# A change to a kernel

A Trainium2 kernel in Tile for eight cores. Each change is traced through the code before it is run; then its result is given, and at the end why.

## The inputs

From the reference program:

~~~python
D_MODEL = 2048
BATCH = 1
SEQ = 1024
DEPTH = 1
N_META = 16
MIX_WIDTH = D_MODEL
CONV_HEADS = 8
CONV_CH = MIX_WIDTH // 2
CONV_K = 31
POOL_WINDOWS = (2, 4, 8, 16)
POOL_GROUPS = len(POOL_WINDOWS)
POOL_CH = MIX_WIDTH - CONV_CH
POOL_GROUP_CH = POOL_CH // POOL_GROUPS
IN_COLS = 2 * CONV_CH + POOL_CH
N_EXPERT_GROUPS = 4
EXPERTS_PER_GROUP = 8
N_EXPERTS = N_EXPERT_GROUPS * EXPERTS_PER_GROUP
TOP_K = 2
EXPERT_HIDDEN = D_MODEL // 4
EXPERT_BLOCK = 128
DEEPNORM_ALPHA = (2.0 * DEPTH) ** 0.25
DEEPNORM_BETA = (8.0 * DEPTH) ** -0.25
LN_EPS = 1e-5
kernel_name = "hymba_conformer_pool_hmoe_deepnorm"
_first_inputs = setup_float32
_narrow_inputs = setup_float32
~~~

The reference program's inputs, by name, type and shape, before any split over the cores:

~~~text
x: bfloat16 [1, 1024, 2048]
meta_tokens: bfloat16 [16, 2048]
ln_in_g: bfloat16 [2048]
ln_in_b: bfloat16 [2048]
w_in: bfloat16 [1, 2048, 3072]
b_in: bfloat16 [1, 3072]
conv_w: bfloat16 [1, 31, 1, 1024]
conv_b: bfloat16 [1, 1024]
conv_ln_g: bfloat16 [1, 1024]
conv_ln_b: bfloat16 [1, 1024]
pool_w: bfloat16 [1, 4, 256, 256]
pool_b: bfloat16 [1, 4, 256]
pool_scale: bfloat16 [1, 1024]
w_out: bfloat16 [1, 2048, 2048]
b_out: bfloat16 [1, 2048]
ln_mix_g: bfloat16 [1, 2048]
ln_mix_b: bfloat16 [1, 2048]
router_group_w: bfloat16 [1, 2048, 4]
router_group_b: bfloat16 [1, 4]
router_expert_w: bfloat16 [1, 2048, 32]
router_expert_b: bfloat16 [1, 32]
w_gate: bfloat16 [1, 32, 2048, 512]
w_up: bfloat16 [1, 32, 2048, 512]
w_down: bfloat16 [1, 32, 512, 2048]
ln_ffn_g: bfloat16 [1, 2048]
ln_ffn_b: bfloat16 [1, 2048]
~~~

## The kernel

This version passes the check below. Parts that the changes do not touch are left out, as marked.

~~~python
import concourse.bass as bass
import concourse.tile as tile
from concourse import mybir
BF = mybir.dt.bfloat16
F32 = mybir.dt.float32
I32 = mybir.dt.int32
U32 = mybir.dt.uint32
ACT = mybir.ActivationFunctionType
ALU = mybir.AluOpType
GROUPS = [list(range(8))]
ALPHA = 2.0 ** 0.25
EPS = 1e-5
HALO = 30
NT = 512 + HALO
ND = 9
def input_shard_spec():
    cg = ("core_b", "hbm")
    return {
        "conv_w": (None, None, None, cg),
        "conv_b": (None, cg),
        "pool_w": (None, cg, None, None),
        "pool_b": (None, cg, None),
        "pool_scale": (None, cg),
    }
def bcast(ap, axis, n):
    v = ap.unsqueeze(axis)
    shape = list(v.shape)
    shape[axis] = n
    return v.to_broadcast(shape)
def kernel(tc, ins, outs):
# ... lines 31 to 35 left out
    dram = tc.tile_pool(name="dram", bufs=1, space=bass.MemoryType.DRAM)
    arena_p = tc.tile_pool(name="arena", bufs=1)
    keep_p = tc.tile_pool(name="keep", bufs=1)
    with dram as dr, arena_p as arena, keep_p as keep:
        K = 1024
        def at(shape, dt, name, off):
            return arena.tile(shape, dt, name=name, offset=off)
        hall = dr.tile([1024, 2048], BF, name="hall")
        part = [dr.tile([1024, 1024], BF, name=f"part{i}") for i in range(2)]
        ET = mybir.EngineType
        def after(inst, first, sync=True):
            cls = mybir.DependencyClass.Sync if sync else mybir.DependencyClass.NoSync
            tc.add_manual_dep(inst.ins, first.ins.name, mybir.DependencyInfo(cls, mybir.DependencyReason.DATA), reason="kernel order")
# ... lines 49 to 55 left out
        w_in = at([128, 3, 16, 256], BF, "w_in", 80 * K)
        def load_w_in():
            for j in (2, 1, 0):
                for q in range(2):
                    nc.sync.dma_start(
                        out=w_in[:, j, q * 8:(q + 1) * 8, :],
                        in_=ins["w_in"][0, q * 1024:(q + 1) * 1024, bass.ds(cg * 256 + j * 1024, 256)].rearrange("(k p) c -> p k c", p=128),
                    )
        S = {}
        def slot(i):
            S[i] = at([128, 8192], BF, f"slot{i}", 16 * i * K)
        def load(nm, e, i, dep=None):
            k = 4 if nm == "w_down" else 16
            v = S[i][:].rearrange("p (k f) -> p k f", k=k)
            hk = k // 2
            src = ins[nm][0, bass.ds(pid + 8 * e, 1)].rearrange("o (k p) f -> p (o k) f", p=128)
            for z in range(2):
                dma = nc.sync.dma_start(out=v[:, z * hk:(z + 1) * hk, :], in_=src[:, z * hk:(z + 1) * hk, :])
                if dep is not None:
                    after(dma, dep)
            return v
        wg, wu, wd = [None] * 4, [None] * 4, [None] * 4
        ident = keep.tile([128, 128], BF, name="ident")
        nc.gpsimd.memset(ident[:], 1.0)
        nc.gpsimd.affine_select(out=ident[:], in_=ident[:], pattern=[[1, 128]], compare_op=ALU.is_equal, fill=0.0, base=0, channel_multiplier=-1)
        identf = keep.tile([128, 128], F32, name="identf")
        nc.vector.tensor_copy(identf[:], ident[:])
        ones = keep.tile([128, 128], BF, name="ones")
        nc.vector.memset(ones[:], 1.0)
        upper = keep.tile([128, 128], BF, name="upper")
        nc.gpsimd.affine_select(out=upper[:], in_=ones[:], pattern=[[1, 128]], compare_op=ALU.is_gt, fill=0.0, base=0, channel_multiplier=-1)
        mhalf = keep.tile([128, 1], F32, name="mhalf")
        nc.vector.memset(mhalf[:], -0.5)
        it256 = keep.tile([128, 256], BF, name="it256")
        nc.gpsimd.iota(it256[:], pattern=[[1, 256]], base=0, channel_multiplier=0, allow_small_or_imprecise_dtypes=True)
        itx = keep.tile([128, 32], F32, name="itx")
        nc.gpsimd.iota(itx[:].rearrange("p (a b) -> p a b", a=8), pattern=[[1, 8], [8, 4]], base=0, channel_multiplier=0, allow_small_or_imprecise_dtypes=True)
        iR = keep.tile([128, 8], F32, name="iR")
        nc.gpsimd.iota(iR[:], pattern=[[1, 8]], base=0, channel_multiplier=0, allow_small_or_imprecise_dtypes=True)
        iP = keep.tile([128, 1], F32, name="iP")
        nc.gpsimd.iota(iP[:], pattern=[[0, 1]], base=0, channel_multiplier=1, allow_small_or_imprecise_dtypes=True)
        tab = keep.tile([128, 8], F32, name="tab")
# ... lines 98 to 100 left out
        tab2 = keep.tile([128, 8], F32, name="tab2")
        nc.vector.memset(tab2[:, 0:4], 0.0)
        nc.vector.memset(tab2[:, 4:8], 1.0)
        invw = keep.tile([128, 1], F32, name="invw")
        nc.vector.tensor_copy(invw[:], tab[:, bass.ds(pid, 1)])
        mpad = keep.tile([128, 1], F32, name="mpad")
        nc.vector.tensor_copy(mpad[:], tab2[:, bass.ds(pid, 1)])
        h1 = keep.tile([128, 2048], BF, name="h1")
        pows = []
        def rstd_of(pool, var, n, tag):
            r = pool.tile([128, 1], F32, name="rstd" + tag)
            t = pool.tile([128, 1], F32, name="vare" + tag)
            nc.vector.tensor_scalar(out=t[:n], in0=var, scalar1=EPS, scalar2=None, op0=ALU.add)
            pows.append(nc.gpsimd.tensor_tensor(out=r[:n], in0=t[:n], in1=mhalf[:n, 0:1], op=ALU.pow))
            return r
        def ln_stats(pool, src, n, tag):
            st = pool.tile([128, 4, 6], F32, name="st" + tag)
            for c in range(4):
                nc.vector.bn_stats(out=st[:n, c, :], in_=src[:n, c * 512:(c + 1) * 512])
            mv = pool.tile([128, 2], F32, name="mv" + tag)
            nc.vector.bn_aggr(out=mv[:n], in_=st[:n])
            return mv, rstd_of(pool, mv[:n, 1:2], n, tag)
        def ln_stats_act(pool, src, junk, tag):
            s12 = pool.tile([128, 2], F32, name="s12" + tag)
            nc.scalar.activation(junk, src[:], ACT.Identity, accum_out=s12[:, 0:1])
            nc.scalar.activation(junk, src[:], ACT.Square, accum_out=s12[:, 1:2])
            mv = pool.tile([128, 2], F32, name="mv" + tag)
            nc.vector.tensor_scalar(out=mv[:], in0=s12[:], scalar1=1.0 / 2048, scalar2=None, op0=ALU.mult)
            m2 = pool.tile([128, 1], F32, name="m2" + tag)
            nc.vector.tensor_mul(m2[:], mv[:, 0:1], mv[:, 0:1])
            nc.vector.tensor_tensor(out=mv[:, 1:2], in0=mv[:, 1:2], in1=m2[:], op=ALU.subtract)
            nc.vector.tensor_scalar(out=mv[:, 1:2], in0=mv[:, 1:2], scalar1=0.0, scalar2=None, op0=ALU.max)
            return mv, rstd_of(pool, mv[:, 1:2], 128, tag)
        with tc.tile_pool(name="pa", bufs=1) as pa:
            rows = pa.tile([64, 128], BF, name="rows")
            nc.vector.memset(rows[:], 0.0)
            r0 = 0
            vec = {}
            def addrows(name, ap, n):
                nonlocal r0
                nc.sync.dma_start(out=rows[r0:r0 + n, :], in_=ap.rearrange("(n p) -> n p", p=128))
                vec[name] = r0
                r0 += n
# ... lines 144 to 154 left out
            cw = pa.tile([32, 256], BF, name="cw")
            nc.sync.dma_start(out=cw[0:31, :], in_=ins["conv_w"][0, :, 0, :])
            pw = pa.tile([128, 2, 256], BF, name="pw")
            nc.sync.dma_start(out=pw[:], in_=ins["pool_w"][0, 0].rearrange("(k p) e -> p k e", p=128))
            load_w_in()
            vr = keep.tile([8, 2048], BF, name="vr")
            for i, ap in enumerate((ins["ln_in_g"][:].unsqueeze(0), ins["ln_in_b"][:].unsqueeze(0), ins["b_out"][0:1, :], ins["ln_mix_g"][0:1, :],
                                    ins["ln_mix_b"][0:1, :], ins["ln_ffn_g"][0:1, :], ins["ln_ffn_b"][0:1, :])):
                nc.sync.dma_start(out=vr[i:i + 1, :], in_=ap)
            nc.sync.dma_start(out=vr[7:8, :], in_=ins["ln_ffn_b"][0:1, :])
# ... lines 165 to 167 left out
            sel = pa.tile([8, 9, 128], BF, name="sel")
            self_ = keep.tile([8, 2, 128], BF, name="self_")
# ... lines 170 to 180 left out
            cols = keep.tile([128, 64], F32, name="cols")
            cwT = pa.tile([128, 2, 32], BF, name="cwT")
            cwTf = pa.tile([128, 2, 32], F32, name="cwTf")
            psA = tc.tile_pool(name="psA", bufs=2, space=bass.MemoryType.PSUM)
            with psA as ps:
# ... lines 186 to 195 left out
                tp0 = ps.tile([128, 64], BF, name="tp0", tag="tp")
                nc.tensor.transpose(tp0[:], rows[:], ident[:64, :64])
                nc.vector.tensor_copy(cols[:], tp0[:])
                for ct in range(2):
                    tp1 = ps.tile([128, 32], BF, name="tp1", tag="tp")
                    nc.tensor.transpose(tp1[:, :31], cw[:31, ct * 128:(ct + 1) * 128], ident[:31, :31])
                    nc.vector.tensor_copy(cwT[:, ct, :31], tp1[:, :31])
                    nc.vector.tensor_copy(cwTf[:, ct, :31], cwT[:, ct, :31])
                def col(name, i=0):
                    return cols[:, vec[name] + i:vec[name] + i + 1]
                pbs = pa.tile([128, 2], F32, name="pbs")
                nc.vector.tensor_mul(pbs[:], cols[:, vec["pb"]:vec["pb"] + 2], cols[:, vec["ps"]:vec["ps"] + 2])
                hT = at([128, 16, NT], BF, "hT", 104 * K)
                for kt in range(16):
                    tp = ps.tile([128, NT], BF, name="tpx", tag="tp")
# ... lines 211 to 230 left out
                for n in range(4):
                    sl = slice(n * 512, (n + 1) * 512)
                    pb_ = ps.tile([128, 512], F32, name="pbc", tag="c")
                    nc.tensor.matmul(pb_[:], lhsT=sel[:, 0, :], rhs=vr[:, sl], start=True, stop=True)
                    nc.vector.scalar_tensor_tensor(out=res[:, sl], in0=res[:, sl], scalar=ALPHA, in1=pb_[:], op0=ALU.mult, op1=ALU.mult)
                zt = at([128, 2048], BF, "zt", 140 * K)
                nc.gpsimd.memset(zt[:], 0.0)
                zparts = [(hp, a) for hp in part for a in range(4)]
                def zero(k):
                    for hp, a in zparts[:k]:
                        nc.sync.dma_start(out=hp[a * 256:(a + 1) * 256, :].rearrange("(p a) d -> p (a d)", p=128), in_=zt[:])
                    del zparts[:k]
                wo = [None] * 4
                def load_wo(q, off, dep=None):
                    wo[q] = at([128, 4, 2048], BF, f"wo{q}", off * K)
                    for z in range(2):
                        dma = nc.sync.dma_start(out=wo[q][:, 2 * z:2 * z + 2, :], in_=ins["w_out"][0, q * 512 + z * 256:q * 512 + (z + 1) * 256, :].rearrange("(k p) c -> p k c", p=128))
                        if dep is not None:
                            after(dma, dep)
                load_wo(2, 64)
                zero(3)
                NH = NT // 2
                def proj(j, ct):
                    p = ps.tile([128, 2, 512], F32, name="pj", tag="big")
                    for s in range(2):
                        for kt in range(16):
                            nc.tensor.matmul(p[:, s, :NH], lhsT=w_in[:, j, kt, ct * 128:(ct + 1) * 128],
                                             rhs=hT[:, kt, s * NH:(s + 1) * NH], start=(kt == 0), stop=(kt == 15))
                    return p
                send = pa.tile([128, 8, 4, 64], BF, name="send")
                d = pa.tile([128, 2, 512], BF, name="d")
                onesf = pa.tile([128, NT], BF, name="onesf")
                nc.vector.memset(onesf[:], 1.0)
                wwin = 2 << cg
                for ct in range(2):
                    pu = proj(2, ct)
                    u = pa.tile([128, NT], F32, name="u")
                    nc.scalar.activation(u[:].rearrange("p (a b) -> p a b", a=2), pu[:, :, :NH], ACT.Identity, bias=col("bu", ct))
                    cs = pa.tile([128, NT + 1], F32, name="cs")
                    nc.vector.memset(cs[:, 0:1], 0.0)
                    nc.vector.tensor_tensor_scan(out=cs[:, 1:NT + 1], data0=onesf[:], data1=u[:], initial=0.0, op0=ALU.mult, op1=ALU.add)
                    win = pa.tile([128, 512], F32, name="win", tag="t2a")
# ... lines 273 to 275 left out
                for ct in range(2):
                    pg = proj(1, ct)
                    sig = pa.tile([128, 2, NH], BF, name="sig")
                    nc.scalar.activation(sig[:], pg[:, :, :NH], ACT.Sigmoid, bias=col("bg", ct))
                    pv = proj(0, ct)
                    v = pa.tile([128, NT], BF, name=f"v{ct}")
                    nc.vector.scalar_tensor_tensor(out=v[:].rearrange("p (a b) -> p a b", a=2), in0=pv[:, :, :NH], scalar=col("ba", ct), in1=sig[:], op0=ALU.add, op1=ALU.mult)
                    nc.vector.tensor_scalar(out=v[:, 0:14], in0=v[:, 0:14], scalar1=mpad[:], scalar2=None, op0=ALU.mult)
                    acc = pa.tile([128, 512], F32, name=f"acc{ct}", tag=f"t2{ct}")
# ... lines 285 to 289 left out
                dm = pa.tile([1, 8], F32, name="dm")
                nc.scalar.activation(dm[:, 0:1], sig[0:1, 0, 0:1], ACT.Sqrt)
                for et in range(2):
                    pp = ps.tile([128, 512], F32, name="pp", tag="c")
# ... lines 294 to 296 left out
                for ct in range(2):
                    pc = ps.tile([128, 512], F32, name="pc", tag="c")
                    for k in range(ND, 31):
                        nc.tensor.matmul(pc[:], lhsT=diag[:, ct, k - ND, :], rhs=vt[ct][:, k:k + 512], start=(k == ND), stop=(k == 30))
                    cadd = nc.vector.tensor_tensor(out=send[:, :, ct, :], in0=pc[:].rearrange("p (s t) -> p s t", s=8), in1=accs[ct][:].rearrange("p (s t) -> p s t", s=8), op=ALU.add)
            load_wo(3, 80)
            load_wo(0, 96)
            zero(1)
            rw = pa.tile([128, 16, 36], BF, name="rw")
            with nc.allow_non_contiguous_dma("router weights"):
                nc.sync.dma_start(out=rw[:, :, 0:4], in_=ins["router_group_w"][0].rearrange("(k p) g -> p k g", p=128))
            nc.sync.dma_start(out=rw[:, :, 4:36], in_=ins["router_expert_w"][0].rearrange("(k p) g -> p k g", p=128))
            rb = pa.tile([128, 36], BF, name="rb")
            nc.sync.dma_start(out=rb[:, 0:4], in_=ins["router_group_b"][0:1, :].to_broadcast([128, 4]))
            nc.sync.dma_start(out=rb[:, 4:36], in_=ins["router_expert_b"][0:1, :].to_broadcast([128, 32]))
            recv = pa.tile([128, 8, 4, 64], BF, name="recv")
            with tc.collective(replica_groups=GROUPS, shared_outs=[recv[:]], sems=1) as cc:
                (s0,) = cc.sems
                inc = cc.remote_dma_broadcast_einops(recv[:], send[:], remote_sem=s0, rearrange="R p S c t -> S p R c t")
                cc.wait_inc(s0, inc, acquire=[recv[:]])
            psB = tc.tile_pool(name="psB", bufs=1, space=bass.MemoryType.PSUM, reuse_waits="tile")
            with psB as ps:
                mixg = at([128, 2048], BF, "mixg", 144 * K)
                mixb = at([128, 2048], BF, "mixb", 148 * K)
                pm = [ps.tile([128, 512], F32, name=f"pm{n}") for n in range(4)]
                for n in range(4):
                    sl = slice(n * 512, (n + 1) * 512)
                    for i, dst in ((3, mixg), (4, mixb)):
                        pb_ = ps.tile([128, 512], F32, name="pbv", tag="s", bufs=2)
# ... lines 326 to 329 left out
                sq = pa.tile([128, 8, 128], BF, name="sq", tag="t21")
                rv = recv[:].rearrange("p r c t -> p r (c t)")
                nc.vector.tensor_mul(sq[:], rv[:, :, 0:128], rv[:, :, 0:128])
                yp = pa.tile([128, 4, 2, 2, 64], BF, name="yp", tag="t2a")
                rh = recv[:].rearrange("p (h g) c t -> p h g c t", h=2)
                got = nc.vector.tensor_copy(yp[:, :, :, 0, :], rh[:, 0, :, 2:4, :])
                nc.scalar.copy(yp[:, :, :, 1, :], rh[:, 1, :, 2:4, :])
                load_wo(1, 112, got)
                pst = ps.tile([128, 2, 128], F32, name="pst", tag="s", bufs=2)
# ... lines 339 to 342 left out
                mu = pa.tile([128, 128], F32, name="mu")
                nc.vector.tensor_scalar(out=mu[:], in0=pst[:, 0, :], scalar1=1.0 / 1024, scalar2=None, op0=ALU.mult)
                musq = pa.tile([128, 128], F32, name="musq", tag="m128")
                nc.vector.tensor_mul(musq[:], mu[:], mu[:])
                var = pa.tile([128, 128], F32, name="var")
                nc.vector.scalar_tensor_tensor(out=var[:], in0=pst[:, 1, :], scalar=1.0 / 1024, in1=musq[:], op0=ALU.mult, op1=ALU.subtract)
                nc.vector.tensor_scalar(out=var[:], in0=var[:], scalar1=0.0, scalar2=EPS, op0=ALU.max, op1=ALU.add)
                rsd = pa.tile([128, 128], F32, name="rsd", tag="m128")
# ... lines 351 to 360 left out
                yc = pa.tile([128, 8, 2, 64], BF, name="yc", tag="t20")
# ... lines 362 to 371 left out
                zero(4)
# ... lines 373 to 375 left out
                st = pa.tile([128, 4, 6], F32, name="stm")
# ... lines 377 to 382 left out
                mvm = pa.tile([128, 2], F32, name="mvm")
                nc.vector.bn_aggr(out=mvm[:], in_=st[:])
                rsm = rstd_of(pa, mvm[:, 1:2], 128, "m")
                nmm = pa.tile([128, 1], F32, name="nmm")
                nc.vector.scalar_tensor_tensor(out=nmm[:], in0=mvm[:, 0:1], scalar=-1.0, in1=rsm[:], op0=ALU.mult, op1=ALU.mult)
                nc.scalar.activation(res[:, 1536:2048], res[:, 1536:2048], ACT.Identity, bias=nmm[:], scale=rsm[:])
                h1T = at([128, 16, 128], BF, "h1T", 136 * K)
                def ag_send(cc, sem, q):
                    hv = hall[:, q * 1024:(q + 1) * 1024]
                    return cc.remote_dma_broadcast_einops(hv, h1[:, q * 1024:(q + 1) * 1024], remote_sem=sem, repeat="R p f -> S (R p) f")
                hvs = [hall[:, q * 1024:(q + 1) * 1024] for q in range(2)]
                for q in range(2):
# ... lines 395 to 402 left out
                    if q == 0:
                        with tc.collective(replica_groups=GROUPS, shared_outs=[hvs[0]], sems=1) as cc:
                            inc = ag_send(cc, cc.sems[0], 0)
                            cc.wait_inc(cc.sems[0], inc, acquire=[hvs[0]])
                    tq = ps.tile([128, 8, 128], BF, name="tq", bufs=2)
                    for k in range(8):
# ... lines 409 to 411 left out
                plg = ps.tile([128, 36], F32, name="plg", tag="s", bufs=2)
                for kt in range(16):
                    nc.tensor.matmul(plg[:], lhsT=h1T[:, kt, :], rhs=rw[:, kt, :], start=(kt == 0), stop=(kt == 15))
                lg = pa.tile([128, 40], F32, name="lg")
# ... lines 416 to 418 left out
                gm = pa.tile([128, 8], F32, name="gm")
                gi = pa.tile([128, 8], U32, name="gi")
                nc.vector.max(out=gm[:], in_=lg[:, 0:8])
                nc.vector.max_index(out=gi[:], in_max=gm[:], in_values=lg[:, 0:8])
                gif = pa.tile([128, 1], F32, name="gif")
                nc.vector.tensor_copy(gif[:], gi[:, 0:1])
                pen = pa.tile([128, 4], F32, name="pen")
                nc.vector.tensor_scalar(out=pen[:], in0=iR[:, 0:4], scalar1=gif[:], scalar2=-1e30, op0=ALU.not_equal, op1=ALU.mult)
                em = pa.tile([128, 4, 8], F32, name="em")
                nc.vector.tensor_tensor(out=em[:], in0=lg[:, 8:40].rearrange("p (a b) -> p a b", a=4), in1=bcast(pen[:], 2, 8), op=ALU.add)
                emf = em[:].rearrange("p a b -> p (a b)")
                et8 = pa.tile([128, 8], F32, name="et8")
                ei8 = pa.tile([128, 8], U32, name="ei8")
                nc.vector.max(out=et8[:], in_=emf)
                nc.vector.max_index(out=ei8[:], in_max=et8[:], in_values=emf)
                ef = pa.tile([128, 2], F32, name="ef")
                nc.vector.tensor_copy(ef[:], ei8[:, 0:2])
                ngm = pa.tile([128, 2], F32, name="ngm")
                nc.vector.tensor_scalar(out=ngm[:, 0:1], in0=gm[:, 0:1], scalar1=-1.0, scalar2=None, op0=ALU.mult)
                nc.vector.tensor_scalar(out=ngm[:, 1:2], in0=et8[:, 0:1], scalar1=-1.0, scalar2=None, op0=ALU.mult)
                eg = pa.tile([128, 4], F32, name="eg")
                gs = pa.tile([128, 1], F32, name="gs")
                nc.scalar.activation(eg[:], lg[:, 0:4], ACT.Exp, bias=ngm[:, 0:1], accum_out=gs[:])
                p2 = pa.tile([128, 1], F32, name="p2")
                nc.scalar.activation(p2[:], et8[:, 1:2], ACT.Exp, bias=ngm[:, 1:2])
                den = pa.tile([128, 1], F32, name="den")
                nc.vector.scalar_tensor_tensor(out=den[:], in0=p2[:], scalar=1.0, in1=gs[:], op0=ALU.add, op1=ALU.mult)
                g12 = pa.tile([128, 2], F32, name="g12")
                nc.vector.reciprocal(g12[:, 0:1], den[:])
                nc.vector.tensor_mul(g12[:, 1:2], g12[:, 0:1], p2[:])
                G = pa.tile([128, 32], F32, name="G")
                G2 = pa.tile([128, 32], F32, name="G2")
# ... lines 451 to 453 left out
                pgt = ps.tile([32, 128], F32, name="pgt", tag="s", bufs=2)
                nc.tensor.transpose(pgt[:], G[:], identf[:])
                GT = pa.tile([32, 128], F32, name="GT")
                nc.vector.tensor_copy(GT[:], pgt[:])
                nc.scalar.activation(dm[:, 2:3], p2[0:1, :], ACT.Silu, scale=0.0)
                GrT = keep.tile([32, 128], F32, name="GrT")
                with tc.collective(replica_groups=GROUPS, shared_outs=[hvs[1], GrT[:]], sems=2) as cc:
                    s2, s1 = cc.sems
                    inc2 = cc.remote_dma_broadcast_einops(GrT[:], GT[:], remote_sem=s2, rearrange="R (S e) t -> S (R e) t", sizes={"e": 4})
                    inc1 = ag_send(cc, s1, 1)
                    cc.wait_inc(s2, inc2, acquire=[GrT[:]])
                    cc.wait_inc(s1, inc1, acquire=[hvs[1]])
        with tc.tile_pool(name="pb", bufs=1, reuse_waits="tile") as pb, tc.tile_pool(name="psC", bufs=1, space=bass.MemoryType.PSUM, reuse_waits="tile") as ps:
            for i in (6, 7, 8):
                slot(i)
            def small(shape, name, dt=F32):
                return keep.tile(shape, dt, name=name)
            pgr = ps.tile([128, 8, 4], F32, name="pgr", tag="tp", bufs=2)
# ... lines 472 to 476 left out
            ppx = ps.tile([128, 2, 8, 4], F32, name="ppx", tag="tp", bufs=2)
# ... lines 478 to 504 left out
            xT = [pb.tile([128, 16, 256], BF, name=f"xT{e}") if e < 2 else at([128, 16, 256], BF, f"xT{e}", (128 + 8 * e) * K) for e in range(4)]
            hb = pb.tile([128, 4, 4, 256], BF, name="hb")
            rf = small([1, 2, 4], "rf")
            ri = small([1, 2, 4], "ri", I32)
            def counts():
                nc.vector.tensor_scalar(out=rf[:, 0, :], in0=cnt[:], scalar1=1.0, scalar2=256.0, op0=ALU.max, op1=ALU.min)
                nc.vector.tensor_scalar(out=rf[:, 1, :], in0=cnt[:], scalar1=128.0, scalar2=511.0, op0=ALU.is_gt, op1=ALU.mult)
                nc.vector.tensor_scalar(out=rf[:, 1, :], in0=rf[:, 1, :], scalar1=1.0, scalar2=None, op0=ALU.add)
                nc.vector.tensor_copy(ri[:], rf[:])
            def index_set(tag):
                return {"g": small([128, 4, 2], "gidx" + tag, U32), "s": small([128, 4, 2], "sidx" + tag, U32), "w": small([128, 4, 2], "gate" + tag),
                        "ix": small([128, 4, 2, 5], "ix" + tag), "t": small([128, 4, 2], "tok" + tag), "i": small([128, 4, 2], "inv" + tag), "sc": ([], [])}
            def onehot(e):
                return xT[2 + e // 2][:].rearrange("p (z r) c -> p z r c", z=2)[:, e % 2]
            def index(e, p_, d_):
                oh = onehot(e)
                for r in range(8):
                    nc.vector.tensor_scalar(out=oh[:, r, :], in0=it256[:], scalar1=p_[:, r, e:e + 1], scalar2=None, op0=ALU.is_equal)
                pix = ps.tile([128, 2, 8], F32, name="pix", tag="tp", bufs=2)
                for b in range(2):
                    for r in range(8):
                        nc.tensor.matmul(pix[:, b, 0:5], lhsT=oh[:, r, b * 128:(b + 1) * 128], rhs=vals[:, r, :], start=(r == 0), stop=(r == 7))
                ix, tok, inv = d_["ix"], d_["t"], d_["i"]
                nc.vector.tensor_copy(ix[:, e], pix[:, :, 0:5])
                nc.vector.scalar_tensor_tensor(out=tok[:, e], in0=ix[:, e, :, 1], scalar=128.0, in1=ix[:, e, :, 0], op0=ALU.mult, op1=ALU.add)
                nc.vector.tensor_copy(d_["g"][:, e, :], tok[:, e])
                nc.vector.tensor_scalar(out=inv[:, e], in0=ix[:, e, :, 4], scalar1=-4096.0, scalar2=4096.0, op0=ALU.mult, op1=ALU.add)
                nc.vector.tensor_tensor(out=d_["s"][:, e, :], in0=tok[:, e], in1=inv[:, e], op=ALU.add)
                nc.vector.tensor_tensor(out=d_["w"][:, e, :], in0=ix[:, e, :, 2], in1=ix[:, e, :, 3], op=ALU.add)
            def gather(e, b, d_, xg):
                return nc.gpsimd.indirect_dma_start(out=xg, out_offset=None, in_=hall[:, :], in_offset=bass.IndirectOffsetOnAxis(ap=d_["g"][:, e, b:b + 1], axis=0))
            def turn(e, b, xg):
                for q in range(2):
                    tq = ps.tile([128, 8, 128], BF, name="tq2", tag="tp", bufs=2)
                    for k in range(8):
                        kt = q * 8 + k
                        nc.tensor.transpose(tq[:, k, :], xg[:, kt * 128:(kt + 1) * 128], ident[:])
                    if q:
                        nc.scalar.copy(xT[e][:, q * 8:(q + 1) * 8, b * 128:(b + 1) * 128], tq[:])
                    else:
                        nc.vector.tensor_copy(xT[e][:, q * 8:(q + 1) * 8, b * 128:(b + 1) * 128], tq[:])
            def load_counts():
                sh, sh2 = [], []
                _, ns = nc.values_load_multi_w_load_instructions(ri[0:1, 0, :], engines=[ET.PE], min_val=1, max_val=256, skip_runtime_bounds_check_because="clamped to 1..256 above")
                _, n2s = nc.values_load_multi_w_load_instructions(ri[0:1, 1, :], engines=[ET.PE, ET.DVE, ET.Activation], min_val=1, max_val=512, skip_runtime_bounds_check_because="1 or 512 by construction")
                for e in range(4):
                    r = nc.tensor.shape_register(e)
                    nc.tensor.move_shape([r], [[(1, ns[e])]])
                    sh.append(r)
                    regs = []
                    for eng in (nc.tensor, nc.vector, nc.scalar):
                        r = eng.shape_register(4 + e)
                        eng.move_shape([r], [[(1, n2s[e])]])
                        regs.append(r)
                    sh2.append(regs)
                return sh, sh2
            def gate_up(e, sh):
                for m2 in range(2):
                    pp = []
                    for wx in (wg[e], wu[e]):
                        p = ps.tile([128, 2, 256], F32, name="pgu", tag="mm", bufs=6)
# ... lines 566 to 573 left out
                    sg = pb.tile([128, 2, 256], BF, name="sg", bufs=2)
                    nc.scalar.activation(sg[:], pp[0][:], ACT.Silu)
                    nc.vector.tensor_tensor(out=hb[:, e, 2 * m2:2 * m2 + 2, :], in0=pp[1][:], in1=sg[:], op=ALU.mult)
            def down(h, e, sh2, d_):
                for b in range(2):
                    yb = xT[b][:, 4 * e:4 * e + 4, :].rearrange("p a c -> p (a c)")
                    pe, dv, ac = sh2[e]
                    for n in range(2):
                        c = (2 * h + n) * 512
                        p = ps.tile([128, 512], F32, name="py", tag="mm", bufs=6)
                        for k in range(4):
                            o, x = p[:], wd[e][:, k, c:c + 512]
                            if b:
                                o, x = o.shape_from_register(pe), x.shape_from_register(pe)
                            nc.tensor.matmul(o, lhsT=hb[:, e, k, b * 128:(b + 1) * 128], rhs=x, start=(k == 0), stop=(k == 3))
                        src, dst = p[:], yb[:, n * 512:(n + 1) * 512]
                        if n:
                            if b:
                                src, dst = src.shape_from_register(ac), dst.shape_from_register(ac)
                            nc.scalar.activation(dst, src, ACT.Identity, scale=d_["w"][:, e, b:b + 1])
                        else:
                            if b:
                                src, dst = src.shape_from_register(dv), dst.shape_from_register(dv)
                            nc.vector.tensor_scalar(out=dst, in0=src, scalar1=d_["w"][:, e, b:b + 1], scalar2=None, op0=ALU.mult)
                    sc = nc.gpsimd.indirect_dma_start(out=part[h][:, :], out_offset=bass.IndirectOffsetOnAxis(ap=d_["s"][:, e, b:b + 1], axis=0),
                                                      in_=yb, in_offset=None, bounds_check=1023, oob_is_err=False)
                    for other in d_["sc"][h]:
                        tc.declare_no_dep(sc.ins, other, reason="a token has one slot per core, so the scatters write different rows")
                    d_["sc"][h].append(sc.ins)
            def early(dep):
                wg[3] = load("w_gate", 3, 6, dep)
                wu[3] = load("w_up", 3, 7, dep)
                wd[0] = load("w_down", 0, 8, dep)
            def late(e):
                if e == 0:
                    wd[1] = load("w_down", 1, 0)
                    wd[2] = load("w_down", 2, 1)
                else:
                    wd[3] = load("w_down", 3, 2)
# ... lines 613 to 615 left out
            for e in (2, 3):
                held.append([xT[e][:].rearrange("p (z r) c -> p z (r c)", z=2)[:, b] for b in range(2)])
            held.append([pb.tile([128, 2048], BF, name=f"xg{b}")[:] for b in range(2)])
            index(0, pos, main)
            g0 = [gather(0, b, main, held[0][b]) for b in range(2)][1]
            for e in range(1, 4):
                index(e, pos, main)
                if e != 2:
                    for e_ in ((1,) if e == 1 else (2, 3)):
                        for b in range(2):
                            gather(e_, b, main, held[e_][b])
            early(g0)
            big = nc.values_load(cmi[0:1, 0:1], min_val=0, max_val=1279, skip_runtime_bounds_check_because="a count of 1024 tokens plus 255 at most")
            with tc.If(big > 511):
                pos2 = small([128, 8, 4], "pos2")
                nc.vector.tensor_copy(pos2[:], pos[:])
                nc.vector.tensor_copy(cnt2[:], cnt[:])
                with tc.For_i(0, big // 256 - 1, 1):
                    nc.vector.tensor_scalar(out=cnt[:], in0=cnt[:], scalar1=-256.0, scalar2=None, op0=ALU.add)
                    nc.vector.tensor_scalar(out=pos2[:], in0=pos2[:], scalar1=-256.0, scalar2=None, op0=ALU.add)
                    counts()
                    for e in range(4):
                        index(e, pos2, more)
                    sh, sh2 = load_counts()
                    for e in range(4):
# ... lines 641 to 654 left out
                    for e in range(3):
                        for b in range(2):
                            gather(e, b, main, held[e][b])
                nc.vector.tensor_copy(cnt[:], cnt2[:])
            counts()
            sh, sh2 = load_counts()
# ... lines 661 to 671 left out
            for n in range(4):
                sl = slice(n * 512, (n + 1) * 512)
                for i, dst in ((5, ffng), (6, ffnb)):
                    pb_ = ps.tile([128, 512], F32, name="pbf", tag="tp", bufs=2)
                    nc.tensor.matmul(pb_[:], lhsT=self_[:, i - 5, :], rhs=vr[:, sl], start=True, stop=True)
                    nc.scalar.copy(dst[:, sl], pb_[:])
            for e in range(4):
                down(0, e, sh2, main)
            with tc.tile_pool(name="pc", bufs=1, reuse_waits="tile") as pc:
                r2 = at([128, 2048], F32, "r2", 56 * K)
                stz = pc.tile([128, 4, 6], F32, name="stz")
                ys = [at([128, 8, 1024], BF, f"ys{h}", (96 + 16 * h) * K) for h in range(2)]
                with tc.collective(replica_groups=GROUPS, shared_outs=[ys[0][:], ys[1][:]], shared_ins=[part[0][:], part[1][:]], sems=2) as cc:
                    incs = []
                    for h in range(2):
                        if h == 1:
                            for e in range(4):
                                down(1, e, sh2, main)
                        incs.append(cc.remote_dma_broadcast_einops(ys[h][:], part[h][:, :], remote_sem=cc.sems[h], rearrange="R (S t) d -> S t R d"))
                    for h in range(2):
                        cc.wait_inc(cc.sems[h], incs[h], acquire=[ys[h][:]])
                for h in range(2):
                    for n in range(2):
                        p = ps.tile([128, 512], F32, name="psum", tag="mm", bufs=6)
                        for r in range(8):
                            nc.tensor.matmul(p[:], lhsT=ident[:], rhs=ys[h][:, r, n * 512:(n + 1) * 512], start=(r == 0), stop=(r == 7))
# ... lines 698 to 701 left out
                mv2 = pc.tile([128, 2], F32, name="mv2")
                nc.vector.bn_aggr(out=mv2[:], in_=stz[:])
                rs2 = rstd_of(pc, mv2[:, 1:2], 128, "z")
                nmr = pc.tile([128, 1], F32, name="nmr")
# ... lines 706 to 714 left out
                with tc.collective(replica_groups=GROUPS, shared_outs=[ev[0][:], ev[1][:]], sems=2) as cc:
                    for q in range(2):
                        inc = cc.remote_dma_broadcast_einops(ev[q][:], fin[:, q * 1024:(q + 1) * 1024], remote_sem=cc.sems[q], repeat="R p f -> S p R f")
                        cc.wait_inc(cc.sems[q], inc, acquire=[ev[q][:]])
                for q in range(2):
                    for h in range(2):
                        nc.sync.dma_start(out=out[0, h * 512:(h + 1) * 512, q * 1024:(q + 1) * 1024].rearrange("(r t) d -> t r d", r=8), in_=ev[q][h * 64:(h + 1) * 64, :, :])
~~~

## The check

Each version is built for the chip and then run in the instruction-level simulator with its race detector on. The run must end, and the outputs must be finite and agree with the reference within bounds. A version can fail by a data race, a semaphore race, a deadlock, NaN or inf, wrong values, a read of memory that it has not written, or a refusal by the build. The simulator fills memory that was never written with NaN and refuses most reads of bytes that still belong to an earlier tile. Tile gives a tile its slot at its first write; tiles of one tag take their slots in the order in which the code first writes them, while other ready work may be reordered; a deadlock over slots is found when the kernel is built.

## Change 1, to the kernel above

~~~diff
--- before.py
+++ after.py
@@ -41,7 +41,7 @@
         def at(shape, dt, name, off):
             return arena.tile(shape, dt, name=name, offset=off)
         hall = dr.tile([1024, 2048], BF, name="hall")
-        part = [dr.tile([1024, 1024], BF, name=f"part{i}") for i in range(2)]
+        part = [hall[:, i * 1024:(i + 1) * 1024] for i in range(2)]
         ET = mybir.EngineType
         def after(inst, first, sync=True):
             cls = mybir.DependencyClass.Sync if sync else mybir.DependencyClass.NoSync
@@ -106,6 +106,7 @@
         mpad = keep.tile([128, 1], F32, name="mpad")
         nc.vector.tensor_copy(mpad[:], tab2[:, bass.ds(pid, 1)])
         h1 = keep.tile([128, 2048], BF, name="h1")
+        own = keep.tile([128, 8], F32, name="own")
         pows = []
         def rstd_of(pool, var, n, tag):
             r = pool.tile([128, 1], F32, name="rstd" + tag)
@@ -157,6 +158,13 @@
             pw = pa.tile([128, 2, 256], BF, name="pw")
             nc.sync.dma_start(out=pw[:], in_=ins["pool_w"][0, 0].rearrange("(k p) e -> p k e", p=128))
             load_w_in()
+            rw = pa.tile([128, 16, 36], BF, name="rw")
+            with nc.allow_non_contiguous_dma("router weights"):
+                nc.sync.dma_start(out=rw[:, :, 0:4], in_=ins["router_group_w"][0].rearrange("(k p) g -> p k g", p=128))
+            nc.sync.dma_start(out=rw[:, :, 4:36], in_=ins["router_expert_w"][0].rearrange("(k p) g -> p k g", p=128))
+            rb = pa.tile([128, 36], BF, name="rb")
+            nc.sync.dma_start(out=rb[:, 0:4], in_=ins["router_group_b"][0:1, :].to_broadcast([128, 4]))
+            nc.sync.dma_start(out=rb[:, 4:36], in_=ins["router_expert_b"][0:1, :].to_broadcast([128, 32]))
             vr = keep.tile([8, 2048], BF, name="vr")
             for i, ap in enumerate((ins["ln_in_g"][:].unsqueeze(0), ins["ln_in_b"][:].unsqueeze(0), ins["b_out"][0:1, :], ins["ln_mix_g"][0:1, :],
                                     ins["ln_mix_b"][0:1, :], ins["ln_ffn_g"][0:1, :], ins["ln_ffn_b"][0:1, :])):
@@ -233,13 +241,6 @@
                     pb_ = ps.tile([128, 512], F32, name="pbc", tag="c")
                     nc.tensor.matmul(pb_[:], lhsT=sel[:, 0, :], rhs=vr[:, sl], start=True, stop=True)
                     nc.vector.scalar_tensor_tensor(out=res[:, sl], in0=res[:, sl], scalar=ALPHA, in1=pb_[:], op0=ALU.mult, op1=ALU.mult)
-                zt = at([128, 2048], BF, "zt", 140 * K)
-                nc.gpsimd.memset(zt[:], 0.0)
-                zparts = [(hp, a) for hp in part for a in range(4)]
-                def zero(k):
-                    for hp, a in zparts[:k]:
-                        nc.sync.dma_start(out=hp[a * 256:(a + 1) * 256, :].rearrange("(p a) d -> p (a d)", p=128), in_=zt[:])
-                    del zparts[:k]
                 wo = [None] * 4
                 def load_wo(q, off, dep=None):
                     wo[q] = at([128, 4, 2048], BF, f"wo{q}", off * K)
@@ -248,7 +249,6 @@
                         if dep is not None:
                             after(dma, dep)
                 load_wo(2, 64)
-                zero(3)
                 NH = NT // 2
                 def proj(j, ct):
                     p = ps.tile([128, 2, 512], F32, name="pj", tag="big")
@@ -300,15 +300,6 @@
                         nc.tensor.matmul(pc[:], lhsT=diag[:, ct, k - ND, :], rhs=vt[ct][:, k:k + 512], start=(k == ND), stop=(k == 30))
                     cadd = nc.vector.tensor_tensor(out=send[:, :, ct, :], in0=pc[:].rearrange("p (s t) -> p s t", s=8), in1=accs[ct][:].rearrange("p (s t) -> p s t", s=8), op=ALU.add)
             load_wo(3, 80)
-            load_wo(0, 96)
-            zero(1)
-            rw = pa.tile([128, 16, 36], BF, name="rw")
-            with nc.allow_non_contiguous_dma("router weights"):
-                nc.sync.dma_start(out=rw[:, :, 0:4], in_=ins["router_group_w"][0].rearrange("(k p) g -> p k g", p=128))
-            nc.sync.dma_start(out=rw[:, :, 4:36], in_=ins["router_expert_w"][0].rearrange("(k p) g -> p k g", p=128))
-            rb = pa.tile([128, 36], BF, name="rb")
-            nc.sync.dma_start(out=rb[:, 0:4], in_=ins["router_group_b"][0:1, :].to_broadcast([128, 4]))
-            nc.sync.dma_start(out=rb[:, 4:36], in_=ins["router_expert_b"][0:1, :].to_broadcast([128, 32]))
             recv = pa.tile([128, 8, 4, 64], BF, name="recv")
             with tc.collective(replica_groups=GROUPS, shared_outs=[recv[:]], sems=1) as cc:
                 (s0,) = cc.sems
@@ -334,6 +325,7 @@
                 rh = recv[:].rearrange("p (h g) c t -> p h g c t", h=2)
                 got = nc.vector.tensor_copy(yp[:, :, :, 0, :], rh[:, 0, :, 2:4, :])
                 nc.scalar.copy(yp[:, :, :, 1, :], rh[:, 1, :, 2:4, :])
+                load_wo(0, 96, got)
                 load_wo(1, 112, got)
                 pst = ps.tile([128, 2, 128], F32, name="pst", tag="s", bufs=2)
                 sqh = sq[:].rearrange("p (h g) (c t) -> p h g c t", h=2, c=2)
@@ -369,7 +361,6 @@
                     slot(i)
                 wg[2] = load("w_gate", 2, 4)
                 wu[2] = load("w_up", 2, 5)
-                zero(4)
                 for kt in range(4):
                     for n in range(4):
                         nc.tensor.matmul(pm[n][:], lhsT=yc[:, kt], rhs=wo[0][:, kt, n * 512:(n + 1) * 512], start=False, stop=False)
@@ -451,10 +442,13 @@
                 nc.vector.tensor_scalar(out=G[:], in0=itx[:], scalar1=ef[:, 0:1], scalar2=g12[:, 0:1], op0=ALU.is_equal, op1=ALU.mult)
                 nc.vector.tensor_scalar(out=G2[:], in0=itx[:], scalar1=ef[:, 1:2], scalar2=g12[:, 1:2], op0=ALU.is_equal, op1=ALU.mult)
                 nc.vector.tensor_add(G[:], G[:], G2[:])
+                gsum = pa.tile([128, 8], F32, name="gsum")
+                nc.vector.tensor_reduce(out=gsum[:], in_=G[:].rearrange("p (a b) -> p a b", a=8), axis=mybir.AxisListType.X, op=ALU.add)
                 pgt = ps.tile([32, 128], F32, name="pgt", tag="s", bufs=2)
                 nc.tensor.transpose(pgt[:], G[:], identf[:])
                 GT = pa.tile([32, 128], F32, name="GT")
                 nc.vector.tensor_copy(GT[:], pgt[:])
+                nc.vector.tensor_scalar(out=own[:], in0=gsum[:], scalar1=0.0, scalar2=None, op0=ALU.is_gt)
                 nc.scalar.activation(dm[:, 2:3], p2[0:1, :], ACT.Silu, scale=0.0)
                 GrT = keep.tile([32, 128], F32, name="GrT")
                 with tc.collective(replica_groups=GROUPS, shared_outs=[hvs[1], GrT[:]], sems=2) as cc:
@@ -595,7 +589,7 @@
                             if b:
                                 src, dst = src.shape_from_register(dv), dst.shape_from_register(dv)
                             nc.vector.tensor_scalar(out=dst, in0=src, scalar1=d_["w"][:, e, b:b + 1], scalar2=None, op0=ALU.mult)
-                    sc = nc.gpsimd.indirect_dma_start(out=part[h][:, :], out_offset=bass.IndirectOffsetOnAxis(ap=d_["s"][:, e, b:b + 1], axis=0),
+                    sc = nc.gpsimd.indirect_dma_start(out=part[h], out_offset=bass.IndirectOffsetOnAxis(ap=d_["s"][:, e, b:b + 1], axis=0),
                                                       in_=yb, in_offset=None, bounds_check=1023, oob_is_err=False)
                     for other in d_["sc"][h]:
                         tc.declare_no_dep(sc.ins, other, reason="a token has one slot per core, so the scatters write different rows")
@@ -616,15 +610,6 @@
             for e in (2, 3):
                 held.append([xT[e][:].rearrange("p (z r) c -> p z (r c)", z=2)[:, b] for b in range(2)])
             held.append([pb.tile([128, 2048], BF, name=f"xg{b}")[:] for b in range(2)])
-            index(0, pos, main)
-            g0 = [gather(0, b, main, held[0][b]) for b in range(2)][1]
-            for e in range(1, 4):
-                index(e, pos, main)
-                if e != 2:
-                    for e_ in ((1,) if e == 1 else (2, 3)):
-                        for b in range(2):
-                            gather(e_, b, main, held[e_][b])
-            early(g0)
             big = nc.values_load(cmi[0:1, 0:1], min_val=0, max_val=1279, skip_runtime_bounds_check_because="a count of 1024 tokens plus 255 at most")
             with tc.If(big > 511):
                 pos2 = small([128, 8, 4], "pos2")
@@ -633,6 +618,7 @@
                 with tc.For_i(0, big // 256 - 1, 1):
                     nc.vector.tensor_scalar(out=cnt[:], in0=cnt[:], scalar1=-256.0, scalar2=None, op0=ALU.add)
                     nc.vector.tensor_scalar(out=pos2[:], in0=pos2[:], scalar1=-256.0, scalar2=None, op0=ALU.add)
+                    early(None)
                     counts()
                     for e in range(4):
                         index(e, pos2, more)
@@ -652,11 +638,17 @@
                     load("w_gate", 0, 0)
                     load("w_up", 0, 1)
                     load("w_gate", 1, 2)
-                    for e in range(3):
-                        for b in range(2):
-                            gather(e, b, main, held[e][b])
                 nc.vector.tensor_copy(cnt[:], cnt2[:])
             counts()
+            index(0, pos, main)
+            g0 = [gather(0, b, main, held[0][b]) for b in range(2)][1]
+            for e in range(1, 4):
+                index(e, pos, main)
+                if e != 2:
+                    for e_ in ((1,) if e == 1 else (2, 3)):
+                        for b in range(2):
+                            gather(e_, b, main, held[e_][b])
+            early(g0)
             sh, sh2 = load_counts()
             for e in range(2):
                 for b in range(2):
@@ -675,26 +667,29 @@
                     pb_ = ps.tile([128, 512], F32, name="pbf", tag="tp", bufs=2)
                     nc.tensor.matmul(pb_[:], lhsT=self_[:, i - 5, :], rhs=vr[:, sl], start=True, stop=True)
                     nc.scalar.copy(dst[:, sl], pb_[:])
+            pick = at([128, 8, 128], BF, "pick", 68 * K)
+            for r in range(8):
+                nc.vector.tensor_scalar(out=pick[:, r, :], in0=ident[:], scalar1=own[:, r:r + 1], scalar2=None, op0=ALU.mult)
             for e in range(4):
                 down(0, e, sh2, main)
             with tc.tile_pool(name="pc", bufs=1, reuse_waits="tile") as pc:
                 r2 = at([128, 2048], F32, "r2", 56 * K)
                 stz = pc.tile([128, 4, 6], F32, name="stz")
                 ys = [at([128, 8, 1024], BF, f"ys{h}", (96 + 16 * h) * K) for h in range(2)]
-                with tc.collective(replica_groups=GROUPS, shared_outs=[ys[0][:], ys[1][:]], shared_ins=[part[0][:], part[1][:]], sems=2) as cc:
+                with tc.collective(replica_groups=GROUPS, shared_outs=[ys[0][:], ys[1][:]], shared_ins=[part[0], part[1]], sems=2) as cc:
                     incs = []
                     for h in range(2):
                         if h == 1:
                             for e in range(4):
                                 down(1, e, sh2, main)
-                        incs.append(cc.remote_dma_broadcast_einops(ys[h][:], part[h][:, :], remote_sem=cc.sems[h], rearrange="R (S t) d -> S t R d"))
+                        incs.append(cc.remote_dma_broadcast_einops(ys[h][:], part[h], remote_sem=cc.sems[h], rearrange="R (S t) d -> S t R d"))
                     for h in range(2):
                         cc.wait_inc(cc.sems[h], incs[h], acquire=[ys[h][:]])
                 for h in range(2):
                     for n in range(2):
                         p = ps.tile([128, 512], F32, name="psum", tag="mm", bufs=6)
                         for r in range(8):
-                            nc.tensor.matmul(p[:], lhsT=ident[:], rhs=ys[h][:, r, n * 512:(n + 1) * 512], start=(r == 0), stop=(r == 7))
+                            nc.tensor.matmul(p[:], lhsT=pick[:, r, :], rhs=ys[h][:, r, n * 512:(n + 1) * 512], start=(r == 0), stop=(r == 7))
                         c = 2 * h + n
                         sl = slice(c * 512, (c + 1) * 512)
                         nc.vector.scalar_tensor_tensor(out=r2[:, sl], in0=h1[:, sl], scalar=ALPHA, in1=p[:], op0=ALU.mult, op1=ALU.add)
~~~

### Trace

**Step 1. Hunks in order.**
- `part` becomes two column views of `hall` (DRAM, 1024×2048 BF).
- New `own`, [128,8] F32, in `keep`.
- The `rw`/`rb` loads move up in `pa`.
- `zt` and `zero` go, with the calls `zero(3)`, `zero(1)` and `zero(4)`.
- `load_wo(0, 96)` moves behind `got`.
- `gsum` and `own` are computed from `G`.
- The scatter target becomes `part[h]`.
- Main index, gather and `early` move from before the `If` to after `counts()`. `early(None)` enters the loop, and the re-gather at the loop's end goes.
- `pick` [128,8,128] BF at 68 K.
- The collective takes `part[0]` and `part[1]`.
- The final matmul uses `pick[:, r, :]`.

**Step 2. Removed zeros.** Rows that no scatter writes used to hold 0. Who writes those bytes now? Collective 0 fills `hall[:, 0:1024]` and the later one fills `hall[:, 1024:2048]`, each with 8 cores × 128 rows = 1024 rows. Both carry `acquire`. An unscattered row therefore holds finite `h1` data, never unwritten memory. The eight zero jobs were 3+1+4, so no call is left over. What remains is to remove the `h1` values from the sum.

**Step 3. The mask.** `itx` has pattern `[[1, 8], [8, 4]]`, so column 4a+b holds expert a+8b. `load` takes `pid + 8 * e`, so column block a belongs to core a. `gsum` reduces over b, giving the gate this token sends to core a, and `own` is 1 where that is positive. For token 5 with experts 3 and 6, `own[5,3]=own[5,6]=1` and the rest are 0. If the second gate underflows to 0, the mask drops a contribution that is itself 0.

`pick[p,r,m] = ident[p,m]*own[p,r]`, and the matmul forms sum over p of `pick[p,r,m]*ys[p,r,n]` = `own[m,r]*ys[m,r,n]`. Partition p of `ys` is local token p, from `"R (S t) d -> S t R d"`. For r=0, 3 and 7 the indices agree, and 0 times a finite `h1` is 0. The mask does replace the zeros.

**Step 4. Can a scatter destroy a row that a later gather needs?** This is the central danger, since a gather reads all 2048 columns. The two experts of a token come from one group: `pen` puts -1e30 on the other groups. Within group e the experts are 8e+0..7, one per core. So a token has at most one expert on a core, hence one slot there.

Loop trip 1 (positions 256..511 of each expert) overwrites only those tokens' rows. Trip 2 reads positions 512 and up. Afterwards main reads positions 0..255. These sets are disjoint.

With the old order the main gathers preceded the loop and those of experts 0 to 2 were repeated at its end; now all of them run after it. Both orders read unmodified rows. An empty slot has `ix`=0, hence gather row 0, possibly already a result row. It is finite, its weight is 0, and `inv`=4096 exceeds `bounds_check=1023`, so nothing is written.

**Step 5. Ordering gather against scatter.** All main `gather` calls precede `down(0, e, ...)`, and both name `hall`, so there is a WAR edge from the tile's access history. The Trainium skill's DMA page says two DMAs through one engine or queue are not ordered, so an edge or a data wait is needed.

`declare_no_dep` drops only scatter-to-scatter edges within one list. Could a second scatter lose its wait on a gather? The declaration names the scatters alone, whose rows differ by step 4. Gathers are not in the list, and in this version their edges stay.

**Step 6. Sends against scatters.** The send of `part[0]` reads columns 0..1023, and the scatters of `down(1, ...)` write columns 1024..2047. The bytes are disjoint. If tracking is coarser than columns, the scatter waits for the send; the send needs only `down(0)`, so no cycle arises. The remote writes into `hall` come before `acquire=[hvs[1]]`, so a scatter cannot meet a peer's late write.

**Step 7. The scatter operand.** `part[1]` starts 1024 elements into a 2048-element row, where `part[h][:, :]` was a whole tensor. The row step must be 2048. The Trainium skill does not say how the builder treats an offset view as an indirect destination, and no printed line settles it. It stays an exposure, not a finding.

**Step 8. `early` in and after the loop.** Slots 6, 7 and 8 (96–144 K) receive `wg[3]`, `wu[3]` and `wd[0]`. Inside the loop the printed reloads touch slots 0, 1 and 2 only. Each trip reloads the same data, and after the `If` `early(g0)` loads again. If the branch is not taken, that last load is the only one, and it precedes the main uses. With `early(None)`, `after` is skipped, but accesses to the same `S[i]` still order the loads.

The first write of slots 6–8 and of `xT[2]`, `xT[3]` (144 and 152 K) now lies inside the `If`. Are the bytes written on the other path too? Yes: the four main `index` calls and `early(g0)` write them before `turn` and `gate_up`. Part of the loop body and `gate_up` are left out. `xT[2]` (144–152 K) does not meet slot 8, which ends at 144 K.

**Step 9. Counts and registers.** Not taken: `counts()`, main indexing, then `load_counts()`. Taken: `cnt` is restored by `tensor_copy(cnt[:], cnt2[:])` first, so `ri` is the main count. `index` reads `pos`, which only `pos2` copies, so the main positions are intact.

**Step 10. `load_wo(0, 96)`.** It covers 96–112 K, over the tail of `w_in` (80–104 K) and the start of `hT` (from 104 K). `got` follows the exchange, which follows `proj`. `wo[0]` is read in the `yc` loop, traced after the load. This closes.

**Step 11. `pick` and small tiles.** `pick` occupies 68–70 K, in slot 4 (`wg[2]`, 64–80 K), and `r2` ends at 64 K. The slot's wait covers the last reader of `wg[2]`. The offsets of `ffng` and `ffnb` are left out. `own` adds 32 bytes in `keep` and `gsum` 32 in `pa`. The Vector operands are F32 or BF in SBUF with F32 scalars, and the PE operands are both BF. `own` is written before the `pa` pool closes and lives in `keep`. `rw` and `rb` keep their pool, and their earlier load has no reader before the logits.

**Step 12. Weighing.** No printed line gives a race, an unwritten read or a wrong value. The riskiest new access is the scatter into `hall`, closed for values by the one-slot-per-core argument and for order by the gathers traced before `down(0, ...)`. The offset indirect view and the first writes inside the `If` hold the doubt. The forecast is a pass.

Verdict before the run: it passes the check (chance of passing: 62 in 100).

### Result

The version was refused by the build.

~~~text
AssertionError: indirect_dma_start: the indexed AP [[2048, 1024], [1, 1024]] (in_ when in_offset is given, out when out_offset is given) must be contiguous. The chip reads each indexed row at base + index * (product of the sizes after the offset axis) and ignores the AP's strides. Index a contiguous view instead, for example flatten the tensor and multiply the indices by the real row stride.
~~~

## Trying a fix

The message says that the indexed operand has row step 2048, 1024 rows and 1024 elements per row, while the chip would step by the product of the sizes after axis 0, which is 1024. Change 1 sets this off with `part = [hall[:, i * 1024:(i + 1) * 1024] for i in range(2)]`, which `down` passes as `out=part[h]`; token t of half 0 would land at element 1024t instead of 2048t. Step 7 raised the exposure and left it open. A repair has to supply contiguous targets in the same storage. Doubled indices over a flattened `hall` would make the scatters of half 1 name bytes that the first send reads. Two contiguous half tiles avoid this, with each `gather` split in two. The other printed indirect transfer, in `gather`, is mended with it.

~~~diff
--- before.py
+++ after.py
@@ -41,6 +41,6 @@
         def at(shape, dt, name, off):
             return arena.tile(shape, dt, name=name, offset=off)
-        hall = dr.tile([1024, 2048], BF, name="hall")
-        part = [hall[:, i * 1024:(i + 1) * 1024] for i in range(2)]
+        hall = [dr.tile([1024, 1024], BF, name=f"hall{i}") for i in range(2)]
+        part = [hall[i][:, :] for i in range(2)]
         ET = mybir.EngineType
         def after(inst, first, sync=True):
@@ -380,7 +380,7 @@
                 h1T = at([128, 16, 128], BF, "h1T", 136 * K)
                 def ag_send(cc, sem, q):
-                    hv = hall[:, q * 1024:(q + 1) * 1024]
+                    hv = hall[q][:, :]
                     return cc.remote_dma_broadcast_einops(hv, h1[:, q * 1024:(q + 1) * 1024], remote_sem=sem, repeat="R p f -> S (R p) f")
-                hvs = [hall[:, q * 1024:(q + 1) * 1024] for q in range(2)]
+                hvs = [hall[q][:, :] for q in range(2)]
                 for q in range(2):
                     for c in range(2):
@@ -527,5 +527,8 @@
                 nc.vector.tensor_tensor(out=d_["w"][:, e, :], in0=ix[:, e, :, 2], in1=ix[:, e, :, 3], op=ALU.add)
             def gather(e, b, d_, xg):
-                return nc.gpsimd.indirect_dma_start(out=xg, out_offset=None, in_=hall[:, :], in_offset=bass.IndirectOffsetOnAxis(ap=d_["g"][:, e, b:b + 1], axis=0))
+                for q in range(2):
+                    g = nc.gpsimd.indirect_dma_start(out=xg[:, q * 1024:(q + 1) * 1024], out_offset=None, in_=hall[q][:, :],
+                                                     in_offset=bass.IndirectOffsetOnAxis(ap=d_["g"][:, e, b:b + 1], axis=0))
+                return g
             def turn(e, b, xg):
                 for q in range(2):
~~~

Both indexed operands are now whole [1024, 1024] tiles, so the row step equals the 1024 that the chip assumes, and the unchanged token indices and bound 1023 stay right. The DRAM total is unchanged, and scatters of half 1 share no tile with the send of half 0. The number of gathers doubles. A left-out use of `hall`, the first writes inside the `If`, or `pick` at 68 K meeting a left-out tile could still fail, so a pass is likely but not certain. Chance of passing: 66 in 100.

The patched version passed the check.

The run confirms that two contiguous half tiles cure the fault for the check; the patched version was not run on a chip. The change's aim stays whole, at the price of two `gather` transfers where one stood. The cause says that the transfer in `gather` "is mended with it", but `in_=hall[:, :]` was contiguous and had no fault; it had to be split because `hall` was. No further place needs mending in the printed code.

## Why change 1 failed

The rule comes from the build's message: the indexed side of an `indirect_dma_start` must be contiguous, because the chip finds a row from the index and the sizes after the offset axis and ignores the strides.

Before change 1 the scatter met this rule, since `part[h][:, :]` was a whole tile with its own rows. The gather's `in_=hall[:, :]` met it too, so the refused operand is the scatter's. Which half was refused is not named; likely `h=0`, the first traced.

On a chip. The build refuses this version, so no program exists and nothing reaches a chip.

The trace in hindsight. Step 7 went wrong. It reached the right operand and the right number ("The row step must be 2048"), then left it as "an exposure, not a finding". It never compared that step with the 1024 elements of the view's second axis. It put the doubt on the offset of `part[1]`, though `part[0]`, which starts at column 0, is strided in the same way. Step 12 listed it as a doubt and forecast a pass.

Other numbers recount correctly: 3+1+4 zero jobs, `pick` at 68 K to 70 K, `w_in` ending at 104 K, `xT[2]` from 144 K to 152 K. The refusal came at build time, so the value and order arguments of steps 2 to 6 were not run for this version. The patched version keeps the mask, the new order and the shared storage, and it passed.

To carry over. When a change turns the indexed side of an `indirect_dma_start` into a slice of a wider tensor, compare the row stride with the product of the sizes after the offset axis. By the message, the indexed view must be contiguous: the two must be equal, and each row must be contiguous in itself.
